# A change to a kernel

A Trainium2 kernel in raw Bass. Each change is traced through the code before it is run; then its result is given, and at the end why.

## The inputs

From the reference program:

~~~python
D_MODEL = 1024
BATCH = 1
SEQ = 512
DEPTH = 2
N_META = 16
EXPAND = 2
D_INNER = EXPAND * D_MODEL
N_A = DEPTH // 2
N_B = DEPTH - N_A
GLA_HEADS = 4
GLA_DK_TOTAL = D_INNER // 2
GLA_HEAD_K = GLA_DK_TOTAL // GLA_HEADS
GLA_HEAD_V = D_INNER // GLA_HEADS
GLA_GATE_RANK = 16
GLA_GATE_NORMALIZER = 16.0
GLA_CHUNK = 16
GLA_IN_COLS = 2 * GLA_DK_TOTAL + D_INNER + GLA_GATE_RANK + D_INNER
FOX_HEADS = 16
FOX_HEAD_DIM = D_INNER // FOX_HEADS
FOX_BLOCK = 128
FOX_IN_COLS = 2 * D_INNER
KV_COLS = 2 * D_INNER + FOX_HEADS
RMS_EPS = 1e-6
NEG_INF = -1e30
kernel_name = "gla_fox_yoco_meta_hybrid"
_drawn_inputs = setup_inputs
def setup_inputs(seed: int = 0) -> dict:
    key = jax.random.key(seed)
    ks = jax.random.split(key, 16)
    f32 = jnp.float32
    nrm = lambda k, shape, scale: jax.random.normal(k, shape, f32) * scale
    return {
        "x": nrm(ks[0], (BATCH, SEQ, D_MODEL), 1.0),
        "meta_tokens": nrm(ks[1], (N_META, D_MODEL), 1.0),
        "norm_g": 1.0 + nrm(ks[2], (DEPTH, D_MODEL), 0.02),
        "gla_w_in": nrm(ks[3], (N_A, D_MODEL, GLA_IN_COLS), D_MODEL ** -0.5),
        "gla_w_gate_up": nrm(ks[4], (N_A, GLA_GATE_RANK, GLA_DK_TOTAL), GLA_GATE_RANK ** -0.5),
        "gla_b_gate": nrm(ks[5], (N_A, GLA_DK_TOTAL), 0.02),
        "gla_head_norm_g": 1.0 + nrm(ks[6], (N_A, GLA_HEAD_V), 0.02),
        "gla_w_out": nrm(ks[7], (N_A, D_INNER, D_MODEL), 0.5 * D_INNER ** -0.5),
        "kv_norm_g": 1.0 + nrm(ks[8], (D_MODEL,), 0.02),
        "fox_w_kv": nrm(ks[9], (D_MODEL, KV_COLS), D_MODEL ** -0.5),
        "fox_b_forget": nrm(ks[10], (FOX_HEADS,), 0.02),
        "fox_w_in": nrm(ks[11], (N_B, D_MODEL, FOX_IN_COLS), D_MODEL ** -0.5),
        "fox_w_out": nrm(ks[12], (N_B, D_INNER, D_MODEL), 0.5 * D_INNER ** -0.5),
        "final_norm_g": 1.0 + nrm(ks[13], (D_MODEL,), 0.02),
    }
def setup_inputs(seed=0):
    import zlib
    import numpy as np
    out = dict(_drawn_inputs(seed))
    spreads = {}
    factors = {'norm_g': 4.274,
     'gla_b_gate': 8.0,
     'gla_head_norm_g': 8.0,
     'kv_norm_g': 8.0,
     'fox_b_forget': 8.0,
     'final_norm_g': 2.746}
    for name, (base, spread) in spreads.items():
        noise = np.random.default_rng([zlib.crc32(name.encode()), seed]).standard_normal(out[name].shape)
        drawn = base * np.exp(spread * noise) if base else spread * noise
        out[name] = __import__('jax').numpy.asarray(drawn.astype(out[name].dtype))
    for name, factor in factors.items():
        out[name] = (out[name] * factor).astype(out[name].dtype)
    return out
~~~

## The kernel

This version passes the check below. Parts that the changes do not touch are left out, as marked.

~~~python
import concourse.bass as bass
from concourse import mybir
from contextlib import ExitStack
F32 = mybir.dt.float32
F32R = mybir.dt.float32r
I32 = mybir.dt.int32
ALU = mybir.AluOpType
ACT = mybir.ActivationFunctionType
AX = mybir.AxisListType
P = 128
D_MODEL = 1024
D_INNER = 2 * D_MODEL
META = 16
SEQ = 512
T = META + SEQ
HALF = T // 2
KT = D_MODEL // P
BLK = 128
NBLK = SEQ // BLK
BANK = 512
CH = 1024
# ... lines 22 to 27 left out
FOX_HEADS = 16
FOX_Q_SCALE = (D_INNER // FOX_HEADS) ** -0.5
YT = D_INNER // P
EPS = 1e-6
LO_RING, HI_RING = 6, 4
# ... lines 33 to 49 left out
SUB_AT = [sum(KEYS[:b]) for b in range(NBLK)]
SUB_ALL = sum(KEYS)
PR_W = [BLK * (b + 2) for b in range(NBLK - 1)] + [T]
# ... lines 53 to 55 left out
AF_ALL = 1408
EXPS = ["qd", "kd", "q32", "k32", "q64", "k64", "kb", "qb", "eb", "qm", "km"]
DIFS = ["32", "64", "128", "end"]
MULS = ["qd", "q32", "q64", "qj3", "qj2", "qj1", "qj0", "qc2", "qc1", "qc0", "kb", "qm", "kd", "k32", "k64", "km"]
ROOTS = ["x", "h0", "h1", "h2", "h3", "x2"]
# ... lines 61 to 66 stand in the diff
def gla_strips(h):
    return [f"Q{h}0", f"Q{h}1", f"K{h}0", f"K{h}1", f"V{h}0", f"R{h}0", f"V{h}1", f"R{h}1", f"V{h}2", f"R{h}2", f"V{h}3", f"R{h}3"]
def gla_jobs(h):
    first = ["Q00", "Q01", "K00", "G00", "G01"] if h == 0 else [f"Q{h}0", f"G{h}1", f"Q{h}1", f"K{h}0"]
    return (first + [f"K{h}1", f"V{h}0", f"R{h}0", f"X{h}0", f"V{h}1", f"R{h}1", f"V{h}2", f"A{h}0", f"X{h}1", f"R{h}2",
                     f"A{h}1", f"X{h}2", f"V{h}3", f"A{h}2", f"X{h}3", f"R{h}3", f"A{h}3"] + ([f"G{h + 1}0"] if h + 1 < GLA_HEADS else []))
def strassen(h):
    return S0 <= h < NS
def fox_group(h):
    return (h + 1) // VH if h + 1 < FOX_HEADS and (h + 1) % VH == 0 else None
def fox_step(h):
    group = fox_group(h)
    if h == 0:
        return ["r0", "q1", "a0", "r1"]
    jobs = [] if h <= 1 or strassen(h) else [f"r{h}"]
    if h + 1 == FOX_HEADS:
        return jobs + [f"a{h}"]
    jobs += [f"k{h + 1}"]
    ends = [] if group is None else [f"m{group}"]
    jobs += [f"a{h}"] + ends if strassen(h + 1) else ends + [f"q{h + 1}", f"a{h}"]
    return jobs + ([] if group is None else [f"u{group}"])
def fox_chunks(h):
    group = fox_group(h)
    if h == 0:
        return ["r0", "q1", "r1"]
    chunks = [] if h <= 1 or strassen(h) else [f"r{h}"]
    if h + 1 < FOX_HEADS:
        chunks += [f"k{h + 1}"]
# ... lines 95 to 101 stand in the diff
_last = {}
for _job in JOBS:
    _area = None
    if _job[0] == "A" or _job in ("LOW", "G00", "G01"):
        PLACE[_job] = 4
    elif _job[0] == "a":
        PLACE[_job] = 7
    elif _job[0] == "u":
        PLACE[_job] = 8
    elif _job[0] in "XG" or _job in ("K00", "LOWF"):
        PLACE[_job] = 6
    elif _job[0] == "k":
        PLACE[_job] = 2
    elif _job[0] == "m":
        PLACE[_job], _area = (0, 0) if _job == "m0" else (3, 2)
    elif _job[0] == "q":
        PLACE[_job] = 0
    elif _job[0] == "r":
        PLACE[_job] = 1
    elif _job[0] == "w":
        PLACE[_job] = 2 - 2 * (int(_job[1:]) % 2)
    else:
        PLACE[_job] = 2 * (_slots % 2)
        _slots += 1
    _area = PLACE[_job] if _area is None else _area
    BEFORE[_job] = _last.get(_area)
# ... lines 128 to 144 stand in the diff
    return ap.rearrange("p (h n) -> p h n", h=2)
def program(nc, xT, consts, vecs, w_low, w_up, w_all, w_f, out, rows_out):
    with ExitStack() as c:
        def sb(name, shape, dt=F32, on=c):
            return on.enter_context(nc.sbuf_tensor(name, shape, dt))
# ... lines 150 to 156 left out
        with ExitStack() as one:
            hT = sb("hT", [P, KT, T], F32, one)
# ... lines 159 to 161 left out
        with ExitStack() as one:
            y = sb("y", [P, YT, T], F32, one)
            raw = sb("raw", [P, LO_RING, CH], F32, one)
        y_lo = sb("y_lo", [P, YT, T], F32R)
        w_lo = sb("w_lo", [P, LO_RING, CH], F32R)
        w_hi = sb("w_hi", [P, HI_RING, CH], F32R)
# ... lines 168 to 177 left out
        with ExitStack() as one:
# ... lines 179 to 203 left out
            with ExitStack() as two_:
                low_raw = sb("low_raw", [P, KT, RANK], F32, two_)
                low_w = sb("low_w", [P, KT, RANK], F32, two_)
        with ExitStack() as one:
            with ExitStack() as two_:
                zh = sb("zh", [P, KT, T], F32R, two_)
                zl = sb("zl", [P, KT, T], F32R, two_)
            with ExitStack() as two_:
                z_hi = sb("z_hi", [P, YT, SEQ], F32R, two_)
                sb("z_rest", [P, YT * META], F32, two_)
# ... lines 214 to 219 stand in the diff
                    fk_lo = sb("fk_lo", [P, T], F32R, three)
                    fv_end = sb("fv_end", [P, VH * P], F32R, three)
                    sub = sb("sub", [P, SUB_ALL], F32, three)
                    cum_t = sb("cum_t", [P, NBLK, FOX_HEADS], F32, three)
                    with ExitStack() as four:
                        ends = sb("ends", [P, 2, AF_ALL], F32, four)
                    a_hi = sb("a_hi", [P, AF_ALL], F32R, three)
                    a_lo = sb("a_lo", [P, AF_ALL], F32R, three)
                    pr1 = sb("pr1", [P, PR_W[1]], F32, three)
                    top = sb("top", [P, NBLK], F32, three)
                    tot = sb("tot", [P, NBLK], F32, three)
# ... lines 231 to 240 left out
                    pr = [sb(f"pr{b}", [P, PR_W[b]], F32, three) if b != 1 else pr1 for b in range(NBLK)]
# ... lines 242 to 272 left out
        ones = cst[:, C_ONES:C_ONES + P]
        def bank(b, c0=0, c1=BANK, p0=0, p1=P):
            return psum[p0:p1, b * BANK + c0:b * BANK + c1]
        def halves(b, rows=P):
# ... lines 277 to 283 stand in the diff
                return [y[0:META, 12 + n, 0:VH * P] for n in range(4)]
            return [ends[0:META, n // 2, n % 2 * VH * P:(n % 2 + 1) * VH * P] for n in range(4)]
        def joined(b):
            return psum[:, (b + 1) * BANK - BLK:(b + 1) * BANK + T - BLK]
        h_keep = nc.dram_tensor("h_keep", (P, KT, SEQ), F32, kind="Internal").ap()
        y_keep = nc.dram_tensor("y_keep", (NS - 1, P, SEQ), F32, kind="Internal").ap()
        sums = nc.dram_tensor("sums", (FOX_HEADS, T), F32, kind="Internal").ap()
        h_loaded = [sem(f"h_loaded{k}") for k in range(KT)]
        w_loaded = [sem(f"w_loaded{n}") for n in range(LO_RING)]
# ... lines 293 to 296 left out
        hi_made, lo_made = sem("hi_made"), sem("lo_made")
        job_done, half_done, sums_done, score_done, rtok_done, prob_done = (
            sem(n) for n in ("job_done", "half_done", "sums_done", "score_done", "rtok_done", "prob_done"))
# ... lines 300 to 311 left out
        t_made, thi_made, tlo_made, sum_made, s1hi_made, s1lo_made, prod_done = (
            sem(n) for n in ("t_made", "thi_made", "tlo_made", "sum_made", "s1hi_made", "s1lo_made", "prod_done"))
        copied, out_made, y_kept, y_back = (sem(n) for n in ("copied", "out_made", "y_kept", "y_back"))
# ... lines 315 to 329 left out
        max_made, prob_made, inv_made, prob_scaled, ahi_made, alo_made, fy_made, zhi_made, zlo_made = (
            sem(n) for n in ("max_made", "prob_made", "inv_made", "prob_scaled", "ahi_made", "alo_made", "fy_made", "zhi_made", "zlo_made"))
        o_made, scaled, final_made, tail_done = (
            sem(n) for n in ("o_made", "scaled", "final_made", "tail_done"))
        def wait_slot(pe, job):
            b = BEFORE[job]
            if b is None:
                return
            kind = b[0]
            if b == "LOW":
                pe.wait_ge(glow_summed, 3)
            elif b == "LOWF":
                pe.wait_ge(f_sum, 3)
            elif kind in "GQKVRXA":
                h, n = int(b[1]), int(b[2])
                if kind == "G":
                    pe.wait_ge(g_read, 2 * h + n + 1)
                elif kind == "Q":
                    pe.wait_ge(q_made, 2 * h + n + 1)
                elif kind == "K":
                    pe.wait_ge(k_made, 2 * h + n + 1)
                elif kind == "V":
                    pe.wait_ge(vt_made, 4 * h + n + 1)
                elif kind == "R":
                    pe.wait_ge(r_made, 4 * h + n + 1)
                elif kind == "X":
                    pe.wait_ge(vlo_made, 4 * h + n + 1)
                else:
                    pe.wait_ge(y_made, 4 * h + n + 1)
            else:
                n = int(b[1:])
                if kind == "W":
                    pe.wait_ge(h_made, n + 1)
                elif kind == "w":
                    pe.wait_ge(o_made, n + 1)
                elif kind == "k":
                    pe.wait_ge(kf_made, n + 1)
                elif kind == "q":
                    pe.wait_ge(qlo_made, n + 1)
                elif kind == "m":
                    pe.wait_ge(end_sum, 3 * n + 1)
                    pe.wait_ge(end_copied, 3 * (n + 1))
                elif kind == "r":
                    pe.wait_ge(fsilu_made, n + 1)
                else:
                    pe.wait_ge(fy_made, n + 1)
        def wait_chunk_used(eng, n):
            name = CHUNKS[n]
            if name[0] == "u":
                g, part = int(name[1]), int(name[2])
                if part < VH - 1:
                    eng.wait_ge(u_used, (VH - 1) * g + part + 1)
                else:
# ... lines 383 to 394 stand in the diff
        @block.sync
        def _(sp):
            def load(n):
                if n >= LO_RING:
                    wait_chunk_used(sp, n - LO_RING)
                sp.dma_start(raw[:, n % LO_RING, :], w_all[AT[CHUNKS[n]]]).then_inc(w_loaded[n % LO_RING], 16)
            for k in range(KT):
                sp.dma_start(hT[:, k, :], xT[:, k, :]).then_inc(h_loaded[k], 16)
                if k == 0:
                    sp.dma_start(raw[:, 0, 0:CH // 2], w_all[0, :, 0:CH // 2]).then_inc(first_loaded, 16)
                if k == 2:
                    sp.dma_start(raw[:, 0, CH // 2:CH], w_all[0, :, CH // 2:CH]).then_inc(w_loaded[0], 16)
            load(1)
            sp.dma_start(ones, consts[:, C_ONES:C_ALL]).then_inc(ones_loaded, 16)
            load(2)
            sp.dma_start(cst[:, 0:C_ONES], consts[:, 0:C_ONES]).then_inc(cst_loaded, 16)
            load(3)
            sp.dma_start(f_raw[:], w_f).then_inc(f_loaded, 16)
            sp.wait_ge(up_hi, 1)
            sp.wait_ge(g_stack_zeroed, 1)
            for r in (R_HI, R_MID):
                sp.dma_start(up_stack[r:r + RANK, :].bitcast(F32), up_h.bitcast(F32)).then_inc(up_stacked, 16)
            sp.wait_ge(up_lo, 1)
            sp.dma_start(up_stack[R_LO:R_LO + RANK, :].bitcast(F32), up_l.bitcast(F32)).then_inc(up_stacked, 16)
            def spread_sums(h):
                if h:
                    sp.wait_ge(biased, NBLK * h)
                else:
                    sp.wait_ge(f_cum, 1)
                    sp.dma_start(sums, fb).then_inc(sums_kept, 16)
                    sp.wait_ge(sums_kept, 16)
                for b in range(NBLK):
                    n = KEYS[b]
                    sp.dma_start(sub[:, SUB_AT[b]:SUB_AT[b] + n], sums[h:h + 1, 0:n].to_broadcast([P, n])).then_inc(sub_loaded[b], 16)
# ... lines 429 to 435 left out
            for n in range(4, len(CHUNKS)):
                if n in spread:
                    spread_sums(spread[n])
                if n in keep:
                    d = keep[n]
                    sp.wait_ge(h_made, d + 1)
                    sp.dma_start(h_keep[:, d, :], hT[:, d, META:T]).then_inc(h_kept, 16)
                if n == CHUNK["w0b"] + LO_RING:
                    done(sp, f"a{FOX_HEADS - 1}")
                    for d in range(KT):
                        sp.dma_start(hT[:, d, META:T], h_keep[:, d, :]).then_inc(h_loaded[d], 16)
                if n in spill:
                    h = spill[n]
                    sp.wait_ge(fy_made, h + 1)
                    sp.dma_start(y_keep[h], fsr(h)).then_inc(y_kept, 16)
                if n == back:
                    sp.wait_ge(prod_done, made(NS - 1, PRODUCTS[-1]))
# ... lines 453 to 459 stand in the diff
                sp.dma_start(out[:, d:d + 2, :], hT[:, d:d + 2, META:META + HS]).then_inc(stored, 16)
            for b in range(2):
                sp.wait_ge(row_dve, b + 1)
                sp.dma_start(rows_out[b * BLK:(b + 1) * BLK, BANK:2 * BANK], t_rows[b][1]).then_inc(stored, 16)
            sp.wait_ge(stored, 16 * (KT // 2 + 2))
            sp.wait_ge(stored_act, 16 * 2)
        @block.gpsimd
        def _(pool):
            nc.gpsimd.memset(y_lo[0:R_ALL, 12:15, :].bitcast(F32), 0.0).then_inc(g_stack_zeroed, 1)
            pool.wait_ge(cst_loaded, 16)
            def mask_sums(h):
                for b in range(NBLK):
                    pool.wait_ge(sub_loaded[b], 16 * (h + 1))
                    diag = sub[:, SUB_AT[b] + KEYS[b] - BLK:SUB_AT[b] + KEYS[b]]
                    nc.gpsimd.tensor_tensor(diag, diag, above, ALU.add).then_inc(sub_made, 1)
            def first_weight_sums():
# ... lines 476 to 479 left out
                for n in (r, q):
                    pool.wait_ge(w_loaded[n % LO_RING], 16 * LOADS[n])
                nc.gpsimd.tensor_tensor(s1_raw[:], w21, w22, ALU.add).then_inc(sum_made, 1)
                pool.wait_ge(sum_made, 1)
                nc.gpsimd.tensor_tensor(w21, w21, w11, ALU.add).then_inc(sum_made, 1)
                wait_chunk_used(pool, e - LO_RING)
                nc.gpsimd.tensor_tensor(s2, s1_raw[:], w11, ALU.add).then_inc(sum_made, 1)
                pool.wait_ge(sum_made, 3)
                nc.gpsimd.tensor_tensor(s4, s2, w12, ALU.add).then_inc(sum_made, 1)
            def later_weight_sums(h):
# ... lines 490 to 492 left out
                s2, s4 = raw[:, e % LO_RING, 0:CH // 2], raw[:, e % LO_RING, CH // 2:CH]
                pool.wait_ge(sum_made, 4 * i + 2)
                wait_chunk_used(pool, e - LO_RING)
                nc.gpsimd.tensor_tensor(s2, s1_raw[:], w11, ALU.add).then_inc(sum_made, 1)
                pool.wait_ge(sum_made, 4 * i + 3)
                nc.gpsimd.tensor_tensor(s4, s2, w12, ALU.add).then_inc(sum_made, 1)
            mask_sums(0)
            first_weight_sums()
            for h in range(FOX_HEADS):
                if h + 1 < FOX_HEADS:
# ... lines 503 to 514 stand in the diff
                    act.wait_ge(w_loaded[n % LO_RING], 16 * LOADS[n])
                    if name[0] == "q" and strassen(int(name[1:])):
                        act.wait_ge(sum_made, 4 * (int(name[1:]) - S0) + 2)
                if n >= HI_RING:
                    wait_chunk_used(act, n - HI_RING)
                nc.scalar.activation(w_hi[:, n % HI_RING, :], raw[:, n % LO_RING, :], ACT.Copy).then_inc(hi_made, 1)
            def ahead(name):
                split(CHUNK[name] + AHEAD)
            hi_next = [CHUNK[f"W{KT - 1}b"] + AHEAD + 1]
            def split_to(name):
                while hi_next[0] <= CHUNK[name]:
                    split(hi_next[0])
                    hi_next[0] += 1
            def root(name, n_values):
# ... lines 529 to 532 left out
                nc.scalar.activation(two(sq[:, 0, :]), halves(4), ACT.Sqrt, scale=1.0 / n_values, bias=eps).then_inc(rooted, 1)
# ... lines 534 to 539 left out
            for k in range(KT):
                act.wait_ge(h_loaded[k], 16)
                nc.scalar.activation(xh[:, k, :], hT[:, k, :], ACT.Copy, scale=vec[:, G_NORM0 + k:G_NORM0 + k + 1]).then_inc(xh_made, 1)
                if k == 0:
                    act.wait_ge(first_loaded, 16)
                    nc.scalar.activation(w_hi[:, 0, 0:CH // 2], raw[:, 0, 0:CH // 2], ACT.Copy).then_inc(first_hi, 1)
                if k == 2:
                    act.wait_ge(w_loaded[0], 16)
                    nc.scalar.activation(w_hi[:, 0, CH // 2:CH], raw[:, 0, CH // 2:CH], ACT.Copy).then_inc(hi_made, 1)
# ... lines 549 to 552 left out
            for k in range(KT):
                if k >= 2:
                    act.wait_ge(added, max(1, k - 2))
                nc.scalar.activation(sq[:, k % 2, :], hT[:, k, :], ACT.Square).then_inc(squared, 1)
# ... lines 557 to 576 left out
            def gate_abs(h, t):
                act.wait_ge(g_read, 2 * h + t + 1)
                if h:
                    act.wait_ge(mul_made, (h - 1) * len(MULS) + MULS.index("qj0") + 1)
# ... lines 581 to 587 left out
            def dif(h, name):
                act.wait_ge(dif_made, h * len(DIFS) + DIFS.index(name) + 1)
            def gla_value(h, v):
# ... lines 591 to 593 left out
                nc.scalar.activation(two(gvt2[v % 2]), halves(slot(f"V{h}{v}")), ACT.Copy).then_inc(vt_made, 1)
# ... lines 595 to 742 left out
            H = FOX_HEADS
# ... lines 744 to 851 left out
            def token_sums_hi(n):
                act.wait_ge(t_made, 4)
                nc.scalar.activation(t_hi[:, n], t_raw[:, n], ACT.Copy).then_inc(thi_made, 1)
            for h in range(H):
# ... lines 856 to 937 left out
                    split_to(f"r{h + 1}")
                    split_to(f"k{h + 2}")
                    fox_values_hi(g)
                    split_to(f"q{h + 2}")
# ... lines 942 to 962 stand in the diff
            nc.scalar.activation(sq[:, d % 2, 0:HS], hT[:, d, cols], ACT.Square).then_inc(sq_made, 1)
            nc.scalar.activation(hT[:, d, cols], hT[:, d, cols], ACT.Copy, scale=vec[:, G_FIN + d:G_FIN + d + 1]).then_inc(scaled, 1)
            act.wait_ge(tail_summed, 1)
            nc.scalar.activation(t_root[:, 0:2], bank(SPREAD, HS, HS + 2), ACT.Sqrt, scale=1.0 / D_MODEL, bias=eps).then_inc(tail_rooted, 1)
            act.wait_ge(o_made, KT + 1)
            nc.scalar.activation(sq[:, d % 2, HS:HS + BLK], hT[:, d, META + HS:META + HS + BLK], ACT.Square).then_inc(sq_made, 1)
            nc.scalar.activation(t_last, hT[:, d, META + HS:T], ACT.Copy, scale=vec[:, G_FIN + d:G_FIN + d + 1]).then_inc(scaled, 1)
# ... lines 970 to 972 left out
            for b in range(2):
                act.wait_ge(tail_turned, b + 1)
                nc.scalar.activation(t_rows[b][0], bank(TURNED[b]), ACT.Copy, scale=t_inv[:, 2 + b:3 + b]).then_inc(row_act, 1)
# ... lines 976 to 978 left out
        @block.vector
        def _(dve):
            def split(n):
                if n >= len(CHUNKS):
# ... lines 983 to 988 stand in the diff
                                        ALU.subtract).then_inc(lo_made, 1)
            def ahead(name):
                split(CHUNK[name] + AHEAD)
            lo_next = [CHUNK["u00"]]
            def split_to(name):
                while lo_next[0] <= CHUNK[name]:
                    split(lo_next[0])
                    lo_next[0] += 1
            def tt(out, a, b, op, made):
                nc.vector.tensor_tensor(out, a, b, op).then_inc(made, 1)
            def inverse(name, dst):
                n = ROOTS.index(name)
                dve.wait_ge(rooted, n + 1)
                nc.vector.reciprocal(dst, sq[:, 0, :]).then_inc(rstd_made, 1)
# ... lines 1003 to 1007 left out
            for k in range(KT):
                dve.wait_ge(xh_made, k + 1)
                nc.vector.scalar_tensor_tensor(xl[:, k, :], hT[:, k, :], vec[:, G_NORM0 + k:G_NORM0 + k + 1], xh[:, k, :].bitcast(F32),
                                               op0=ALU.mult, op1=ALU.subtract).then_inc(xl_made, 1)
# ... lines 1012 to 1014 left out
                if k == 2:
                    dve.wait_ge(hi_made, 1)
# ... lines 1017 to 1049 left out
            def gate_min(h, t):
                dve.wait_ge(g_abs, 2 * h + t + 1)
                col = B_GATE + h * CT + t
                nc.vector.tensor_scalar(s2[:, t, :], s2[:, t, :], vec[:, col:col + 1], 0.0, ALU.add, ALU.min).then_inc(g_min, 1)
            def gate_sums(h):
# ... lines 1055 to 1058 left out
                for t in range(CT):
                    nc.vector.tensor_tensor_scan(b_[:, t, :], reset, s2[:, t, :], 0.0, ALU.mult, ALU.add).then_inc(g_cum, 1)
# ... lines 1061 to 1064 left out
            def exped(h, name):
                dve.wait_ge(exp_made, h * len(EXPS) + EXPS.index(name) + 1)
# ... lines 1067 to 1282 left out
            H = FOX_HEADS
# ... lines 1284 to 1431 left out
            x11, x12, x21, x22 = quarter(x2n, 0, 0), quarter(x2n, 0, 1), quarter(x2n, 1, 0), quarter(x2n, 1, 1)
# ... lines 1433 to 1489 left out
            for h in range(H):
# ... lines 1491 to 1579 left out
                    end_values_lo(g)
                    split_to(f"r{h + 1}")
                    split_to(f"k{h + 2}")
                    fox_values_lo(g)
                    split_to(f"q{h + 2}")
# ... lines 1585 to 1608 stand in the diff
                    done(dve, f"w{d}")
                else:
                    dve.wait_ge(tail_done, 1)
                cols = slice(META + half * HS, META + half * HS + HS)
                tt(hT[:, d, cols], bank(slot(f"w{d}") + half, 0, HS), hT[:, d, cols], ALU.add, o_made)
            def last_roots(half):
                dve.wait_ge(tail_rooted, half + 1)
                nc.vector.reciprocal(t_inv[:, 2 * half:2 * half + 2], t_root[:, 2 * half:2 * half + 2]).then_inc(tail_root, 1)
                dve.wait_ge(tail_root, half + 1)
# ... lines 1618 to 1633 left out
            dve.wait_ge(o_made, KT + 1)
# ... lines 1635 to 1638 left out
            for b in range(2):
                dve.wait_ge(tail_turned, b + 1)
                nc.vector.tensor_scalar(t_rows[b][1], bank(TURNED[b] + 1), t_inv[:, 2 + b:3 + b], None, ALU.mult).then_inc(row_dve, 1)
        @block.tensor
        def _(pe):
            def weights(name):
                n = CHUNK[name]
                pe.wait_ge(lo_made, n + 1)
                return w_hi[:, n % HI_RING, :].rearrange("p (k n) -> p k n", n=P), w_lo[:, n % LO_RING, :].rearrange("p (k n) -> p k n", n=P)
# ... lines 1648 to 1659 left out
            def strip(job, x, before=None):
                w = weights(job)
                wait_slot(pe, job)
                project(whole(job), w, x, range(KT), 0, KT - 1, before).then_inc(job_done, 1)
            def strip_late(job, x):
                w = weights(job)
                wait_slot(pe, job)
                project([(bank(slot(job)), 0, SEQ)], w, x, range(KT), 0, KT - 1).then_inc(job_done, 1)
# ... lines 1668 to 1698 left out
            PARTS = ((0, 0), (0, 1), (1, 0))
# ... lines 1700 to 1883 left out
                    i = nc.tensor.transpose(bank(slot("m0") + 1, CUM_AT + FOX_HEADS * b, CUM_AT + FOX_HEADS * (b + 1)),
                                            fb[:, META + BLK * b:META + BLK * (b + 1)], ident[0:FOX_HEADS, 0:FOX_HEADS])
# ... lines 1886 to 1935 left out
            def transpose_probs(h):
# ... lines 1937 to 1945 left out
                for j in range(1, NBLK + 1):
                    bk, c0 = PT_AT[j]
                    rows = BLK if j < NBLK else META
# ... lines 1949 to 1965 left out
            H = FOX_HEADS
            zs = (z_hi[:], z_lo)
            def z_ready(k):
                pe.wait_ge(zlo_made, k + 1)
            def out_late(d, half, ktiles, before=None):
                w = weights(f"w{d}{half}")
                return project([(bank(slot(f"w{d}")), 0, SEQ)], w, zs, ktiles, 0, 15, before)
# ... lines 1973 to 1975 left out
            def product(o, w, k0, x):
# ... lines 1977 to 1980 left out
            x11, x12, x21, x22 = ([quarter(x, k, t) for x in xq] for k in range(2) for t in range(2))
# ... lines 1982 to 1985 left out
            def first_products(h):
                i = h - S0
                w = weights(f"r{h}")
                if i:
                    pe.wait_ge(out_made, output(h - 1, "12"))
# ... lines 1991 to 1995 left out
                if i == 0:
                    pe.wait_ge(tlo_made, 4)
# ... lines 1998 to 2000 left out
            def middle_products(h):
                product(bank(7, HS, SEQ), weights(f"e{h}"), 0, mt2)
                w = weights(f"q{h}")
                pe.wait_ge(copied, h - S0 + 1)
# ... lines 2005 to 2007 left out
            def last_product(h):
                pe.wait_ge(out_made, output(h, "22"))
                product(bank(0, 0, HS), weights(f"e{h}"), 4, x22)
            for h in range(H):
# ... lines 2012 to 2015 left out
                if strassen(h):
                    pe.wait_ge(out_made, output(h, "21"))
# ... lines 2018 to 2021 left out
                    key_part(h + 1, range(n, KT)).then_inc(job_done, 1)
# ... lines 2023 to 2025 left out
                else:
# ... lines 2027 to 2029 left out
                    late_part(f"r{h}", range(n, KT)).then_inc(job_done, 1)
# ... lines 2031 to 2034 left out
                    else:
                        wait_slot(pe, "w0")
                        out_late(0, "a", range(0, 8), z_ready).then_inc(half_done, 1)
                last = fox_group(h) is not None
                if h + 1 < H and strassen(h + 1):
# ... lines 2040 to 2042 left out
                    pe.wait_ge(out_made, output(h + 1, "11"))
# ... lines 2044 to 2050 left out
                if strassen(h):
                    pe.wait_ge(out_made, output(h, "12"))
# ... lines 2053 to 2060 left out
                else:
                    out_late(0, "b", range(8, 12), z_ready)
                    wait_slot(pe, "w1")
                    out_late(1, "a", range(0, 8)).then_inc(half_done, 1)
                fox_attend(h)
                if h == 0:
                    late_part("r1", range(6, KT)).then_inc(job_done, 1)
                if last:
                    fox_values((h + 1) // VH)
            out_late(0, "b", range(12, 15), z_ready)
# ... lines 2071 to 2080 stand in the diff
            def last_sum(x, col, t0, src, start, stop):
                return nc.tensor.matmul(bank(x, col, col + 1), src[:, t0:t0 + BLK], ones[:, 0:1], start=start, stop=stop)
            def turned(b, d0, d1):
                t0 = META + HS + b * BLK
                for d in range(d0, d1):
# ... lines 2086 to 2092 stand in the diff
            pe.wait_ge(acc_made, KT - 1 + KT - 1)
            for b in range(2):
                i = last_sum(SPREAD, HS + b, b * BLK, acc, True, True)
            i.then_inc(tail_summed, 1)
            last_part(1, "b", range(8, 11))
# ... lines 2098 to 2102 left out
            last_part(1, "b", range(11, 16)).then_inc(job_done, 1)
# ... lines 2104 to 2114 left out
def kernel(x, meta_tokens, norm_g, gla_w_in, gla_w_gate_up, gla_b_gate, gla_head_norm_g, gla_w_out, kv_norm_g,
# ... lines 2116 to 2125 left out
    def rows(w, r0, nk, c0, n):
        return w[r0:r0 + nk * P, c0:c0 + n].reshape(nk, P, n).transpose(1, 0, 2).reshape(P, nk * n)
    w1, wo1 = arr(gla_w_in)[0], arr(gla_w_out)[0]
    wkv, w2, wo2 = arr(fox_w_kv), arr(fox_w_in)[0], arr(fox_w_out)[0]
    half = D_INNER // 2
    o_k, o_v, o_low, o_r = half, 2 * half, 2 * half + D_INNER, 2 * half + D_INNER + RANK
# ... lines 2132 to 2138 stand in the diff
            h, t = int(name[1]), int(name[2])
            base, per_head = {"Q": (0, CT), "K": (o_k, CT), "V": (o_v, VT), "R": (o_r, VT)}[name[0]]
            chunks.append(strip(w1, base + (h * per_head + t) * P))
        elif name[0] == "u":
            g, part = int(name[1]), int(name[2])
            chunks.append(rows(wkv, 2 * part * P, 2, D_INNER + g * VH * P, VH * P))
        else:
            w, base = {"k": (wkv, 0), "q": (w2, 0), "r": (w2, D_INNER)}[name[0]]
            chunks.append(strip(w, base + n * P))
    vec = np.zeros((P, V_ALL), np.float32)
    for at, a in ((G_NORM0, arr(norm_g)[0]), (G_KV, kv_norm_g), (G_NORM1, arr(norm_g)[1]), (G_FIN, final_norm_g),
                  (B_GATE, arr(gla_b_gate)[0]), (G_HEAD, arr(gla_head_norm_g)[0])):
# ... lines 2151 to 2182 left out
~~~

## The check

Each version is built for the chip and then run in the instruction-level simulator with its race detector on. The run must end, and the outputs must be finite and agree with the reference within bounds. A version can fail by a data race, a semaphore race, a deadlock, NaN or inf, wrong values, a read of memory that it has not written, or a refusal by the build. The simulator fills memory that was never written with NaN and refuses most reads of bytes that still belong to an earlier tile.

## Change 1, to the kernel above

~~~diff
--- before.py
+++ after.py
@@ -61,6 +61,8 @@
 HS = SEQ // 2
 VH = 4
 S0, NS = 2, 15
+PAIRS, QR = (3, 5), 6
+SW = QR * P
 WARM = 12
 R_HI, R_MID, R_LO, R_ALL = 0, 32, 64, 64 + META
 ROOT_AT, CUM_AT = 272, 432
@@ -95,7 +97,7 @@
         chunks += [f"r{h + 1}", f"q{h + 1}", f"e{h + 1}"] if strassen(h + 1) else [f"q{h + 1}"]
     return chunks + ([] if group is None else [f"u{group}{c}" for c in range(VH)])
 JOBS = (["LOW"] + [j for h in range(GLA_HEADS) for j in gla_jobs(h)] + [f"W{d}" for d in range(KT)]
-        + ["LOWF", "m0", "k0", "u0", "k1", "q0"] + [j for h in range(FOX_HEADS) for j in fox_step(h)] + [f"w{d}" for d in range(KT)])
+        + ["LOWF", "m0", "k0", "u0", "k1", "q0"] + [j for h in range(FOX_HEADS) for j in fox_step(h)] + ["w0", "w1", "w2", f"w{KT - 1}"])
 JOB = {j: n for n, j in enumerate(JOBS)}
 PLACE, BEFORE = {}, {}
 _slots = 0
@@ -128,17 +130,28 @@
     _last[_area] = _job
 CHUNKS = ([c for h in range(GLA_HEADS) for c in gla_strips(h)] + [f"W{d}{half}" for d in range(KT) for half in "ab"]
           + ["k0", "u00", "u01", "u02", "u03", "k1", "q0"] + [x for h in range(FOX_HEADS) for x in fox_chunks(h)]
-          + [f"w{d}{half}" for d in range(KT) for half in "ab"])
+          + [f"w{d}{half}" for d in range(3) for half in "ab"] + [f"s{p}{i}" for p in range(len(PAIRS)) for i in range(7)]
+          + [f"w{KT - 1}{half}" for half in "ab"])
 CHUNK = {c: n for n, c in enumerate(CHUNKS)}
-LOADED = [c for c in CHUNKS if c[0] != "e"]
+def loaded(c):
+    return c[0] != "e" and not (c[0] == "s" and c[2] in "456")
+LOADED = [c for c in CHUNKS if loaded(c)]
 AT = {c: n for n, c in enumerate(LOADED)}
-LOADS = [sum(CHUNKS[m][0] != "e" for m in range(n % LO_RING, n + 1, LO_RING)) for n in range(len(CHUNKS))]
+LOADS = [sum(loaded(CHUNKS[m]) for m in range(n % LO_RING, n + 1, LO_RING)) for n in range(len(CHUNKS))]
 PRODUCTS = (1, 5, 2, 6, 7, 4, 3)
 def made(h, product):
     return len(PRODUCTS) * (h - S0) + PRODUCTS.index(product) + 1
 OUTPUTS = ("11", "n5", "m", "22", "21", "12")
 def output(h, name):
     return len(OUTPUTS) * (h - S0) + OUTPUTS.index(name) + 1
+TAIL = ("7", "4", "n", "1", "2", "m", "5", "6", "3")
+def tail_made(p, name):
+    return len(PRODUCTS) * (NS - S0) + len(TAIL) * p + TAIL.index(name) + 1
+TAIL_OUT = ("4", "n", "2", "m", "1", "5", "u2", "u3", "21")
+def tail_output(p, name):
+    return len(OUTPUTS) * (NS - S0) + len(TAIL_OUT) * p + TAIL_OUT.index(name) + 1
+def tail_sum(p, n):
+    return 4 * (NS - S0) + 4 * p + n
 def span(j):
     return BLK * j, min(BLK, T - BLK * j)
 def two(ap):
@@ -214,6 +227,12 @@
                 with ExitStack() as three:
                     y_hi = sb("y_hi", [P, YT, T], F32R, three)
                 with ExitStack() as three:
+                    t2_hi = sb("t2_hi", [P, 4, QR, HS], F32R, three)
+                    s_raw = sb("s_raw", [P, 3, SW], F32, three)
+                    with ExitStack() as four:
+                        yr = sb("yr", [P, 2 * QR, SEQ], F32, four)
+                    yl = sb("yl", [P, 2 * QR, SEQ], F32R, three)
+                with ExitStack() as three:
                     fq_hi = sb("fq_hi", [P, SEQ], F32R, three)
                     fq_lo = sb("fq_lo", [P, SEQ], F32R, three)
                     fk_hi = sb("fk_hi", [P, T], F32R, three)
@@ -277,7 +296,12 @@
             return psum[0:rows, b * BANK:(b + 2) * BANK].rearrange("p (h n) -> p h n", h=2)[:, :, 0:HALF]
         def slot(job):
             return PLACE[job]
-        TURNED = (PLACE[f"w{KT - 2}"], 6)
+        TURNED = (PLACE["w2"], 6)
+        def tail_quarters(x):
+            return [x[:, k * QR:(k + 1) * QR, t * HS:(t + 1) * HS] for k in range(2) for t in range(2)]
+        T2_ORDER, T2_HI_ORDER = (2, 1, 3, 0), (2, 3, 0, 1)
+        T2_RAW, T2_LO = ([q[i] for i in (3, 0, 1, 2)] for q in (tail_quarters(yr), tail_quarters(yl)))
+        m1, u23 = pr[0][:, 0:HS], two(pr[2][:, 0:SEQ])
         SPREAD, SUMMED = PLACE[f"w{KT - 1}"], (4, 5)
         def end_groups(g):
             if VH * g >= NS:
@@ -383,12 +407,14 @@
                     eng.wait_ge(job_done, JOB[f"u{g}"] + 1)
             elif name[0] in "rqe" and strassen(int(name[1:])):
                 eng.wait_ge(prod_done, made(int(name[1:]), {"r": 2, "e": 3, "q": 4}[name[0]]))
+            elif name[0] == "s":
+                eng.wait_ge(prod_done, tail_made(int(name[1]), "nnmm563"[int(name[2])]))
             elif name[0] not in "Ww":
                 eng.wait_ge(job_done, JOB[name] + 1)
             elif name[2] == "b":
                 eng.wait_ge(job_done, JOB[name[0:2]] + 1)
             else:
-                eng.wait_ge(half_done, int(name[1]) + 1 + (KT if name[0] == "w" else 0))
+                eng.wait_ge(half_done, int(name[1]) + 1 if name[0] == "W" else KT + 1 + min(int(name[1]), 3))
         def done(eng, job):
             eng.wait_ge(job_done, JOB[job] + 1)
         block = c.enter_context(nc.Block())
@@ -453,7 +479,11 @@
                     sp.wait_ge(y_kept, 16 * (NS - 1))
                     for h in range(NS - 1):
                         sp.dma_start(y[:, h, 0:SEQ], y_keep[h]).then_inc(y_kept if h < YT // 2 else y_back, 16)
-                if CHUNKS[n][0] != "e":
+                if n == CHUNK[f"r{FOX_HEADS - 1}"] + LO_RING:
+                    done(sp, f"r{FOX_HEADS - 1}")
+                    for r in range(2 * QR):
+                        sp.dma_start(yr[:, r, :], y_keep[r]).then_inc(y_back, 16)
+                if loaded(CHUNKS[n]):
                     load(n)
             for d in range(0, KT, 2):
                 sp.wait_ge(final_made, d // 2 + 1)
@@ -503,12 +533,31 @@
                     mask_sums(h + 1)
                 if S0 < h + 2 < NS:
                     later_weight_sums(h + 2)
+            for p in range(len(PAIRS)):
+                a11, a12 = (raw[:, CHUNK[f"s{p}{i}"] % LO_RING, 0:SW] for i in (2, 3))
+                if p:
+                    pool.wait_ge(lo_made, CHUNK[f"s{p - 1}6"] + 1)
+                n = CHUNK[f"s{p}2"]
+                pool.wait_ge(w_loaded[n % LO_RING], 16 * LOADS[n])
+                pool.wait_ge(sum_made, tail_sum(p, 2))
+                nc.gpsimd.tensor_tensor(s_raw[:, 1], s_raw[:, 0], a11, ALU.subtract).then_inc(sum_made, 1)
+                pool.wait_ge(w_loaded[(n + 1) % LO_RING], 16 * LOADS[n + 1])
+                pool.wait_ge(sum_made, tail_sum(p, 3))
+                nc.gpsimd.tensor_tensor(s_raw[:, 2], a12, s_raw[:, 1], ALU.subtract).then_inc(sum_made, 1)
         @block.scalar
         def _(act):
             def split(n):
                 if n >= len(CHUNKS):
                     return
                 name = CHUNKS[n]
+                if name[0] == "s" and name[2] in "456":
+                    i = int(name[2]) - 4
+                    act.wait_ge(sum_made, tail_sum(int(name[1]), (1, 3, 4)[i]))
+                    wait_chunk_used(act, n - HI_RING)
+                    nc.scalar.activation(w_hi[:, n % HI_RING, 0:SW], s_raw[:, i], ACT.Copy).then_inc(hi_made, 1)
+                    return
+                if name[0] == "s" and name[2] == "0":
+                    act.wait_ge(sum_made, tail_sum(int(name[1]), 2))
                 if name[0] == "e":
                     act.wait_ge(sum_made, 4 * (int(name[1:]) - S0 + 1))
                 else:
@@ -942,21 +991,45 @@
                 if h == H - 2:
                     done(act, f"k{H - 1}")
                     z_high(0, 8)
-            ahead("w0b")
+            split_to("w2a")
             z_high(H - 1, H)
-            for d in range(KT - 1):
-                if d:
-                    ahead(f"w{d}a")
-                act.wait_ge(o_made, d + 1)
+            def tail_token_sum_hi(n):
+                done(act, f"a{H - 1}")
+                act.wait_ge(t_made, 4 + T2_ORDER.index(n) + 1)
+                nc.scalar.activation(t2_hi[:, n], T2_RAW[n], ACT.Copy).then_inc(thi_made, 1)
+            def out_square(d, n):
+                act.wait_ge(o_made, n)
                 if d >= 2:
                     act.wait_ge(acc_made, KT - 1 + max(1, d - 2))
                 nc.scalar.activation(sq[:, d % 2, 0:SEQ], hT[:, d, META:T], ACT.Square).then_inc(sq_made, 1)
                 nc.scalar.activation(hT[:, d, META:T], hT[:, d, META:T], ACT.Copy, scale=vec[:, G_FIN + d:G_FIN + d + 1]).then_inc(scaled, 1)
-                if d:
-                    ahead(f"w{d}b")
+            tail_token_sum_hi(T2_HI_ORDER[0])
+            split_to("w2b")
+            tail_token_sum_hi(T2_HI_ORDER[1])
+            out_square(0, 1)
+            out_square(1, 2)
+            tail_token_sum_hi(T2_HI_ORDER[2])
+            tail_token_sum_hi(T2_HI_ORDER[3])
+            split_to("s01")
+            out_square(2, 3)
+            split_to("s03")
+            for p, d in enumerate(PAIRS):
+                split_to(f"s{p}4")
+                act.wait_ge(prod_done, tail_made(p, "1"))
+                if p:
+                    act.wait_ge(out_made, tail_output(p - 1, "u2"))
+                nc.scalar.activation(m1, bank(0, 0, HS), ACT.Copy).then_inc(copied, 1)
+                split_to(f"s{p}6")
+                if p + 1 < len(PAIRS):
+                    split_to(f"s{p + 1}1")
+                    out_square(d, d + 2)
+                    out_square(d + 1, d + 2)
+                    split_to(f"s{p + 1}3")
+                else:
+                    split_to(f"w{KT - 1}b")
+                    out_square(d, d + 2)
+                    out_square(d + 1, d + 2)
             d = KT - 1
-            ahead(f"w{d}a")
-            ahead(f"w{d}b")
             act.wait_ge(acc_made, KT - 1 + d - 1)
             cols = slice(META, META + HS)
             act.wait_ge(o_made, KT)
@@ -983,6 +1056,13 @@
                     return
                 name = CHUNKS[n]
                 dve.wait_ge(hi_made, n + 1)
+                if name[0] == "s":
+                    p, i = int(name[1]), int(name[2])
+                    if i > 3:
+                        wait_chunk_used(dve, n - LO_RING)
+                        nc.vector.tensor_tensor(w_lo[:, n % LO_RING, 0:SW], s_raw[:, i - 4], w_hi[:, n % HI_RING, 0:SW].bitcast(F32), ALU.subtract).then_inc(lo_made, 1)
+                        return
+                    dve.wait_ge(sum_made, tail_sum(p, (2, 1, 3, 4)[i]))
                 if name[0] == "r" and strassen(int(name[1:])):
                     dve.wait_ge(sum_made, 4 * (int(name[1:]) - S0 + 1))
                 nc.vector.tensor_tensor(w_lo[:, n % LO_RING, :], raw[:, n % LO_RING, :], w_hi[:, n % HI_RING, :].bitcast(F32),
@@ -1585,24 +1665,107 @@
                 if h == H - 2:
                     z_low(0, 8)
             z_low(H - 1, H)
-            ahead("w0b")
-            for d in range(KT - 1):
-                if d:
-                    ahead(f"w{d}a")
-                done(dve, f"w{d}")
-                dve.wait_ge(h_loaded[d], 32)
-                tt(hT[:, d, META:T], bank(slot(f"w{d}")), hT[:, d, META:T], ALU.add, o_made)
+            split_to("w2a")
+            x11, x12, x21, x22 = tail_quarters(yr)
+            def tail_token_sums():
+                dve.wait_ge(y_back, 16 * (NS - 1 - YT // 2 + 2 * QR))
+                tt(x12, x22, x12, ALU.subtract, t_made)
+                dve.wait_ge(t_made, 5)
+                tt(x11, x12, x11, ALU.add, t_made)
+                dve.wait_ge(t_made, 6)
+                tt(x21, x11, x21, ALU.subtract, t_made)
+                tt(x22, x22, x11, ALU.subtract, t_made)
+            def tail_token_sum_lo(n):
+                dve.wait_ge(t_made, 8)
+                dve.wait_ge(thi_made, 4 + T2_HI_ORDER.index(n) + 1)
+                tt(T2_LO[n], T2_RAW[n], t2_hi[:, n].bitcast(F32), ALU.subtract, tlo_made)
+            def out_squares_sum(d):
                 dve.wait_ge(sq_made, KT + d + 1)
                 if d == 1:
                     tt(acc[:, 0:SEQ], sq[:, 0, 0:SEQ], sq[:, 1, 0:SEQ], ALU.add, acc_made)
                 elif d > 1:
                     dve.wait_ge(acc_made, KT - 1 + d - 1)
                     tt(acc[:, 0:SEQ], acc[:, 0:SEQ], sq[:, d % 2, 0:SEQ], ALU.add, acc_made)
-                if d:
-                    ahead(f"w{d}b")
+            def out_add(d):
+                done(dve, f"w{d}")
+                dve.wait_ge(h_loaded[d], 32)
+                tt(hT[:, d, META:T], bank(slot(f"w{d}")), hT[:, d, META:T], ALU.add, o_made)
+            def tail_weight_sums(p):
+                a21, a22, a11 = (raw[:, CHUNK[f"s{p}{i}"] % LO_RING, 0:SW] for i in (0, 1, 2))
+                for i in range(3):
+                    n = CHUNK[f"s{p}{i}"]
+                    dve.wait_ge(w_loaded[n % LO_RING], 16 * LOADS[n])
+                    if i == 1:
+                        if p:
+                            dve.wait_ge(sum_made, tail_sum(p, 0))
+                            dve.wait_ge(lo_made, CHUNK[f"s{p - 1}4"] + 1)
+                        else:
+                            done(dve, f"a{H - 1}")
+                        tt(s_raw[:, 0], a21, a22, ALU.add, sum_made)
+                dve.wait_ge(sum_made, tail_sum(p, 1))
+                tt(a21, a11, a21, ALU.subtract, sum_made)
+            first_half, second_half = slice(META, META + HS), slice(META + HS, T)
+            def tail_add(p, dst, product, src, after, name, op=ALU.add):
+                dve.wait_ge(prod_done, tail_made(p, product))
+                if after:
+                    dve.wait_ge(out_made, tail_output(p, after))
+                if name:
+                    tt(dst, dst, src, op, out_made)
+                else:
+                    tt(dst, dst, src, op, o_made)
+            tail_token_sums()
+            out_add(0)
+            split_to("w2b")
+            out_add(1)
+            tail_token_sum_lo(2)
+            out_squares_sum(1)
+            tail_token_sum_lo(3)
+            tail_weight_sums(0)
+            split_to("s01")
+            split_to("s03")
+            tail_token_sum_lo(0)
+            tail_token_sum_lo(1)
+            out_add(2)
+            for p, d in enumerate(PAIRS):
+                dve.wait_ge(h_loaded[d], 32)
+                dve.wait_ge(h_loaded[d + 1], 32)
+                if p:
+                    split_to(f"s{p}3")
+                tail_add(p, hT[:, d + 1, first_half], "4", bank(2, 0, HS), None, "4", ALU.subtract)
+                tail_add(p, hT[:, d + 1, META:T], "n", bank(7), "4", "n")
+                split_to(f"s{p}4")
+                if p:
+                    out_squares_sum(PAIRS[p - 1])
+                    out_squares_sum(PAIRS[p - 1] + 1)
+                else:
+                    out_squares_sum(2)
+                tail_add(p, hT[:, d, first_half], "2", bank(1, 0, HS), None, "2")
+                split_to(f"s{p}5")
+                tail_add(p, hT[:, d, META:T], "m", bank(4), "2", "m")
+                split_to(f"s{p}6")
+                dve.wait_ge(copied, NS - S0 + p + 1)
+                tail_add(p, hT[:, d, first_half], "1", m1, "m", "1")
+                both = hT[:, d:d + 2, second_half]
+                tail_add(p, both, "5", bank(5, 0, HS).rearrange("p (a n) -> p a n", a=1).to_broadcast([P, 2, HS]), "1", "5")
+                if p + 1 < len(PAIRS):
+                    tail_weight_sums(p + 1)
+                else:
+                    split_to(f"w{KT - 1}a")
+                dve.wait_ge(prod_done, tail_made(p, "6"))
+                tt(u23[:, 0], bank(6, 0, HS), m1, ALU.add, out_made)
+                dve.wait_ge(out_made, tail_output(p, "u2"))
+                tt(u23[:, 1], bank(3, 0, HS), u23[:, 0], ALU.add, out_made)
+                split_to(f"s{p + 1}0" if p + 1 < len(PAIRS) else f"w{KT - 1}b")
+                tail_add(p, hT[:, d + 1, first_half], "6", u23[:, 1], "u3", "21")
+                tail_add(p, both, "6", u23, "u3", None)
+                if p + 1 < len(PAIRS):
+                    split_to(f"s{p + 1}1")
+                dve.wait_ge(o_made, d + 1)
+                dve.wait_ge(out_made, tail_output(p, "21"))
+                tail_add(p, hT[:, d, second_half], "3", bank(2, 0, HS), None, None)
+            out_squares_sum(KT - 3)
+            out_squares_sum(KT - 2)
             d = KT - 1
-            ahead(f"w{d}a")
-            ahead(f"w{d}b")
             dve.wait_ge(h_loaded[d], 32)
             def last_add(half):
                 if half:
@@ -2071,10 +2234,40 @@
             out_late(1, "b", range(8, 12))
             out_late(0, "b", range(15, 16), z_ready).then_inc(job_done, 1)
             out_late(1, "b", range(12, 16)).then_inc(job_done, 1)
-            for d in range(2, KT - 1):
-                wait_slot(pe, f"w{d}")
-                out_late(d, "a", range(0, 8)).then_inc(half_done, 1)
-                out_late(d, "b", range(8, 16)).then_inc(job_done, 1)
+            wait_slot(pe, "w2")
+            out_late(2, "a", range(0, 8)).then_inc(half_done, 1)
+            out_late(2, "b", range(8, 16)).then_inc(job_done, 1)
+            b11, b12, b21, b22 = ([q for q in qs] for qs in zip(*(tail_quarters(z) for z in zs)))
+            def tail_product(o, name, x):
+                w = weights(name)
+                for k in range(QR):
+                    for a, b in PARTS:
+                        i = nc.tensor.matmul(o, w[a][:, k, :], x[b][:, k, :], start=k == a == b == 0, stop=k == QR - 1 and a == 1)
+                i.then_inc(prod_done, 1)
+            def tail_rest(o, names):
+                for n, name in enumerate(names):
+                    w = weights(name)
+                    for k in range(2):
+                        for a, b in PARTS:
+                            i = nc.tensor.matmul(o, w[a][:, QR + k, :], zs[b][:, 2 * QR + 2 * n + k, :], start=n == k == a == b == 0, stop=n == k == a == 1)
+                i.then_inc(prod_done, 1)
+            def tail_x(n):
+                pe.wait_ge(tlo_made, 4 + (2, 3, 0, 1).index(n) + 1)
+                return t2_hi[:, n], T2_LO[n]
+            for p in range(len(PAIRS)):
+                if p:
+                    pe.wait_ge(out_made, tail_output(p - 1, "u3"))
+                tail_product(bank(3, 0, HS), f"s{p}0", tail_x(2))
+                pe.wait_ge(o_made, 3 + 2 * p)
+                tail_product(bank(2, 0, HS), f"s{p}1", tail_x(3))
+                tail_rest(bank(7), (f"s{p}0", f"s{p}1"))
+                tail_product(bank(0, 0, HS), f"s{p}2", b11)
+                tail_product(bank(1, 0, HS), f"s{p}3", b21)
+                tail_rest(bank(4), (f"s{p}2", f"s{p}3"))
+                tail_product(bank(5, 0, HS), f"s{p}4", tail_x(0))
+                tail_product(bank(6, 0, HS), f"s{p}5", tail_x(1))
+                pe.wait_ge(out_made, tail_output(p, "4"))
+                tail_product(bank(2, 0, HS), f"s{p}6", b22)
             def last_part(half, part, ktiles):
                 w = weights(f"w{KT - 1}{part}")
                 return project([(bank(slot(f"w{KT - 1}") + half, 0, HS), half * HS, half * HS + HS)], w, zs, ktiles, 0, 15)
@@ -2086,7 +2279,8 @@
                     i = nc.tensor.transpose(bank(TURNED[b] + d // 4, d % 4 * P, d % 4 * P + P), hT[:, d, t0:t0 + BLK] if d < KT - 1 else t_last[:, b * BLK:b * BLK + BLK], ident)
                 return i
             last = f"w{KT - 1}"
-            wait_slot(pe, last)
+            pe.wait_ge(copied, NS - S0 + len(PAIRS))
+            pe.wait_ge(out_made, tail_output(len(PAIRS) - 1, "2"))
             last_part(0, "a", range(0, 8))
             last_part(0, "b", range(8, 16)).then_inc(tail_done, 1)
             last_part(1, "a", range(0, 8)).then_inc(half_done, 1)
@@ -2132,7 +2326,11 @@
     chunks = []
     for name in LOADED:
         n = int("".join(x for x in name if x.isdigit()))
-        if name[0] in "Ww":
+        if name[0] == "s":
+            d, i = PAIRS[int(name[1])] + (int(name[2]) < 2), int(name[2]) % 2
+            at = [*range(QR * i, QR * i + QR), 2 * QR + 2 * i, 2 * QR + 2 * i + 1]
+            chunks.append(np.concatenate([rows(wo2, P * k, 1, d * P, P) for k in at], axis=1))
+        elif name[0] in "Ww":
             half_rows = name[-1] == "b"
             chunks.append(rows(wo1 if name[0] == "W" else wo2, CH * half_rows, KT, n * P, P))
         elif name[0] in "QKVR":
~~~

### Trace

1. Hunks in order.
- Constants: `PAIRS=(3,5)`, `QR=6`, `SW=768`.
- `JOBS`/`CHUNKS`: w3 to w6 become chunks s00..s06 and s10..s16. `loaded` excludes s·4, s·5 and s·6, and `LOADED`/`LOADS` follow it.
- Count helpers: `tail_made`, `tail_output`, `tail_sum` for `prod_done`, `out_made`, `sum_made`.
- SBUF: `t2_hi`, `s_raw`, and `yr` with `yl` on the same bytes. `m1` and `u23` are views of `pr[0]` and `pr[2]`. `TURNED` uses w2's place.
- `wait_chunk_used`: an s case and new `half_done` counts.
- sync: `yr` reloaded from `y_keep`, on `y_back`.
- gpsimd: two weight sums per pair.
- scalar, vector, tensor: new splits, token sums, products in banks 0 to 7, and combining adds. The last job has new waits.
- host: packing of the s chunks.

2. Algebra first. `tail_token_sums` leaves x12 = B22−B12 (T3), x11 = T3+B11 (T2), x21 = T2−B21 (T4) and x22 = B22−T2 (T1). `T2_RAW` reorders these as (x22, x11, x12, x21) = T1, T2, T3, T4. The weight sums are S1 = a21+a22, S3 = a11−a21, S2 = S1−a11 and S4 = a12−S2. Products 7, 4, 1, 2, 5, 6, 3 pair them as S3T3, A22T4, A11B11, A12B21, S1T1, S2T2, S4B22. The adds give C11 = P1+P2, C21 = u3−P4, C12 = u2+P5+P3 and C22 = u3+P5, which is correct. The four leftover k tiles, 12 to 15, go into banks 7 and 4. The packing places tiles 12,13 in even chunks and 14,15 in odd ones, matching `2 * QR + 2 * n + k`.

3. Are the counters matched to issue order? PE increments `prod_done` in order 7,4,n,1,2,m,5,6,3, the same as `TAIL`. Vector increments `out_made` in order 4,n,2,m,1,5,u2,u3,21, the same as `TAIL_OUT`. `half_done` reaches 8 after W7, then 9, 10, 11 for w0a, w1a, w2a and 12 for w7a. `KT + 1 + min(int(name[1]), 3)` gives the same values.

4. Ring indices relative to r15: w0a +1, w0b +2, w1a +3, w1b +4, w2a +5, w2b +6, s00 +7 … s06 +13, s10 +14 … s16 +20, w7a +21, w7b +22. The high half of s04 waits for s00, released at n of pair 0, and s06 waits for s02, released at m. For pair 1, s10 waits for s03 at m and s13 for s06 at 3. PE reaches each of those products without the waiting chunk, so the ring alone makes no cycle.

5. PSUM reuse. Bank 2 at pair 0 waits `o_made` 3 (w2 has been read) and at pair 1 waits 5. Product 3 waits for output 4. The other banks at pair 1 sit behind `tail_output(p - 1, "u3")`, which follows the n, 2, m, 1, 5 and u2 reads on vector. The last job waits `copied` 15 for bank 0 and output 2 of pair 1 for bank 1. These orders hold through semaphores, as the Trainium skill's PSUM page asks per bank.

6. Is `yl` over `yr` safe? The low part subtracts element by element into the same address. Every `tail_token_sum_lo` waits `t_made` 8 and the matching `thi_made`, so no sum still reads the quarter being overwritten.

7. `y_back` receives twelve more DMAs, and `tail_token_sums` waits 16·18 = 288, the full total. Can an older wait for the first six loads be met by the new ones? sync waits only for r15 before issuing the new loads. The lines with the older wait are left out, so this stays open.

8. Now the cross-engine order on scalar and vector around w2 and the s chunks. Scalar's program after `z_high(H - 1, H)` is: token sum 2, `split_to("w2b")`, token sum 3, `out_square(0, 1)`, `out_square(1, 2)`, token sums 0 and 1, `split_to("s01")`, `out_square(2, 3)`, `split_to("s03")`.
Vector's program is: `tail_token_sums()`, `out_add(0)`, `split_to("w2b")`, `out_add(1)`, `tail_token_sum_lo(2)`, `out_squares_sum(1)`, `tail_token_sum_lo(3)`, `tail_weight_sums(0)`, `split_to("s01")`, `split_to("s03")`, `tail_token_sum_lo(0)`, `tail_token_sum_lo(1)`, `out_add(2)`.

9. First trips. Token sum 2 on scalar needs `t_made` 5, which vector supplies. `out_square(0, 1)` needs `o_made` 1 from `out_add(0)`, and `out_square(1, 2)` needs 2 from `out_add(1)`. Vector's `out_squares_sum(1)` waits `sq_made` KT+2, which scalar has by then supplied. s00's high part waits `sum_made` `tail_sum(0, 2)`, made by `tail_weight_sums(0)`. Both engines get through `split_to("s01")`.

10. Next trip. Is `o_made` 3 available to scalar at `out_square(2, 3)`? That call starts with `act.wait_ge(o_made, n)`, n = 3. Increments of `o_made` come only from `out_add` (w0, w1, w2 give 1, 2, 3), from `tail_add` with no name, and from the last adds. Everything after w2 follows `out_add(2)` on vector, so the third increment is `out_add(2)`.

11. Can vector reach `out_add(2)`? It must first run `split_to("s03")`, which begins for s02 with `dve.wait_ge(hi_made, n + 1)`. `hi_made` rises by one per chunk from scalar's `split`. Scalar makes s02 and s03 only in `split_to("s03")`, which stands after `out_square(2, 3)`. Does anything else split s02 earlier? The printed scalar code stops at `split_to("s01")`, whose loop ends at `CHUNK["s01"]`.

12. So scalar waits for vector's `out_add(2)`, and vector waits for scalar's high half of s02. Each engine runs its own stream in order, and the code is raw Bass, so nothing moves `out_add(2)` ahead. PE cannot break the cycle: w2 is computed, but PE then waits `o_made` 3 before product 4. gpsimd makes S2 and S4 but increments neither `hi_made` nor `o_made`. The hang occurs on every schedule.

13. Remaining places. In the pair loop, `out_square(d, d + 2)` at p=0 waits `o_made` 5 after scalar has split to s11. Vector reaches 5 having needed only up to `split_to("s11")`, so no second cycle lies there. `m1` and `u23` lie behind left-out allocations, so their distance from `yl` cannot be formed.

14. Weighing: the cycle between `out_square(2, 3)` and vector's early `split_to("s03")` is certain from printed lines. The `y_back` sharing is only possible, and could be reported earlier if the unseen wait is exposed. The forecast is a deadlock, with scalar held at `o_made` 3 and vector at `hi_made` for s02.

Verdict before the run: it deadlocks (chance of passing: 4 in 100).

### Result

The version failed with a semaphore race.

~~~text
SemaphoreRace: SP (I-473) increments semaphore 194:y_back from 96 to 112 and is not ordered after Activation (I-2329)'s wait for it >= 96, which can be met by SP (I-462) (incremented it to 16), SP (I-463) (incremented it to 32), SP (I-464) (incremented it to 48), SP (I-465) (incremented it to 64), SP (I-466) (incremented it to 80), SP (I-467) (incremented it to 96) and also by SP (I-463) (incremented it to 32), SP (I-464) (incremented it to 48), SP (I-465) (incremented it to 64), SP (I-466) (incremented it to 80), SP (I-467) (incremented it to 96) and this update: on hardware the wait may pass after either.
~~~

## Trying a fix

Step 7 left this sharing open. SP's six `y` loads for `h` 8 to 13 take `y_back` from 0 to 96; Activation's wait in left-out lines needs 96. The change's first `yr` load, I-473, raises it to 112. SP waits only for r15, which orders neither Activation's wait nor the landing of the older DMAs first, so a new increment can replace a counted one. A repair can separate the counts or add an order. `sums_kept` is already at 16 through SP's own printed wait, so the twelve `yr` loads can take it to 208 for vector; a new semaphore would add to an unseen total. Steps 10 to 12 also hold: with vector's order kept, scalar must split s02 and s03 before `out_square(2, 3)`, or that deadlock follows.

~~~diff
--- before.py
+++ after.py
@@ -483,5 +483,5 @@
                     done(sp, f"r{FOX_HEADS - 1}")
                     for r in range(2 * QR):
-                        sp.dma_start(yr[:, r, :], y_keep[r]).then_inc(y_back, 16)
+                        sp.dma_start(yr[:, r, :], y_keep[r]).then_inc(sums_kept, 16)
                 if loaded(CHUNKS[n]):
                     load(n)
@@ -1012,6 +1012,6 @@
             tail_token_sum_hi(T2_HI_ORDER[3])
             split_to("s01")
+            split_to("s03")
             out_square(2, 3)
-            split_to("s03")
             for p, d in enumerate(PAIRS):
                 split_to(f"s{p}4")
@@ -1669,5 +1669,5 @@
             x11, x12, x21, x22 = tail_quarters(yr)
             def tail_token_sums():
-                dve.wait_ge(y_back, 16 * (NS - 1 - YT // 2 + 2 * QR))
+                dve.wait_ge(sums_kept, 16 * (1 + 2 * QR))
                 tt(x12, x22, x12, ALU.subtract, t_made)
                 dve.wait_ge(t_made, 5)
~~~

`y_back` ends at 96 again, and SP's wait for `sums_kept` 16 precedes every new increment; vector's 208 counts all thirteen DMAs. Scalar's s02 and s03 splits need only w2's halves on PE, so vector reaches `out_add(2)`. No space or semaphore is added. The risks are a left-out use of `sums_kept` and an overlap of `yr`, `s_raw`, `m1` or `u23` with live bytes in left-out allocations, which the first race could have hidden. Chance of passing: 69 in 100.

The patched version passed the check.

The run confirms that moving the twelve `yr` loads to `sums_kept` clears the race, and that the whole version, which was not run on a chip, ends with right values. `y_back` is back at the total that Activation's wait expects, so the patch cures the fault and adds no order for it. Moving `out_square(2, 3)` behind the s02 and s03 splits gives up its earlier place; no run tested that hunk alone. That no left-out line uses `sums_kept` in a conflicting way rested on unseen code.

## Why change 1 failed

The deciding rule is about a wait for at least a count. An increment that the wait did not count, and that could replace a counted one, must be ordered after the wait, or after the increments that the wait counted. In the earlier kernel Activation's wait equalled the whole total of `y_back`, so nothing extra could meet it.

A chip is exposed too. The Trainium skill's DMA page reports stale reads when DMAs in flight share a semaphore and a later one's engine increments fill the count. How often this kernel would meet it was not run.

The trace in hindsight. Step 7 touched the fault and dropped it: "The lines with the older wait are left out, so this stays open." The printed code carried it further. `then_inc(y_kept if h < YT // 2 else y_back, 16)` gives `y_back` its former total, some engine must wait on it to read the reloaded tiles, and the new increments are gated by `job_done` of r15. PE reaches `z_ready` only after r15's `late_part`, so no printed line makes r15 prove that those reads began.

Step 14 then called that fault only possible and forecast a deadlock. The cycle in steps 8 to 12 does follow from the printed lines: `out_square(2, 3)` before scalar's `split_to("s03")`, and vector's `split_to("s03")` before `out_add(2)`. The reported failure came first, and the hang itself was not run. The patched version lacks the cycle: scalar splits to s03 before `out_square(2, 3)`, while vector keeps its order.

To carry over. When a change adds DMAs on a semaphore that already has a wait for its former total, check that the issuing engine first waits for something done after that wait, or for the counted increments themselves; otherwise count the new DMAs on a semaphore with no such wait open. A count from a third engine is not enough unless it depends on one of the two.
